# Ordering of the ScalarE Square passes over a shared PSUM scratch tile in a hand-synchronised, looped row normalisation

A Trainium2 kernel in Tile, reviewed for correctness before it was run.

## The reference

~~~python
import numpy as np
def setup_inputs():
    batch = 256
    channels = 256
    length = 4096
    return {
        "x": np.random.randn(batch, channels, length).astype(np.float32),
        "eps": np.float32(1e-5),
    }
def reference(x: np.ndarray, eps: np.float32) -> np.ndarray:
    mean = np.mean(x, axis=2, keepdims=True)
    var = np.var(x, axis=2, keepdims=True)
    return ((x - mean) / np.sqrt(var + eps)).astype(np.float32)
import numpy as _np_drawn
_drawn = setup_inputs
def setup_inputs():
    _np_drawn.random.seed(60284312)
    return _drawn()
~~~

## The kernel before

This version failed with a data race:

~~~text
RaceCondition: Single-core race (core 0)
WRITE(junk_62) without proper synchronization with prior op WRITE(junk_62) which is Activation instruction #1, but this WRITE is only synchronized with Activation instructions through #0.
Prior Instruction I-500 : ACT Activation wait:S[means]>=1 out=[dt.float32@junk_62_set:[[4096, 128], [1, 4096]], dt.float32@ss0_75_set:[[4, 128], [1, 1]]] in=[dt.float32@x0_63_set:[[16384, 128], [1, 4096]], dt.float32@nmean0_72_set:[[4, 128], [1, 1]], 1, 0] func=ActivationFunctionType.Square  update:S[own_a]++1
Current Instruction I-502 : ACT Activation wait:S[means]>=2 out=[dt.float32@junk_62_set:[[4096, 128], [1, 4096]], dt.float32@ss0_75_set+1:[[4, 128], [1, 1]]] in=[dt.float32@x0_63_set+4096:[[16384, 128], [1, 4096]], dt.float32@nmean0_72_set+1:[[4, 128], [1, 1]], 1, 0] func=ActivationFunctionType.Square  update:S[own_a]++1
~~~

~~~python
from contextlib import ExitStack
import concourse.bass as bass
import concourse.tile as tile
from concourse import bass_utils, mybir
from concourse._compat import with_exitstack
@with_exitstack
def kernel_body(
    ctx: ExitStack,
    tc: tile.TileContext,
    x: bass.AP,
    eps: bass.AP,
    out: bass.AP,
):
    nc = tc.nc
    fp32 = mybir.dt.float32
    AX = mybir.AxisListType
    AF = mybir.ActivationFunctionType
    ALU = mybir.AluOpType
    P = 128
    K = 4
    BUFS = 3
    C = 64
    x_flat = x.flatten_outer_dims()
    out_flat = out.flatten_outer_dims()
    n, d = x_flat.shape
    assert n % (P * K) == 0 and d % C == 0
    ntiles = n // (P * K)
    x_t = x_flat.rearrange("(t p k) d -> t p k d", p=P, k=K)
    out_t = out_flat.rearrange("(t p k) d -> t p k d", p=P, k=K)
    half = K // 2
    h0 = n - P * K
    x_h = x_flat[h0:n, :].rearrange("(h p k) d -> h p k d", p=P, k=half)
    out_h = out_flat[h0:n, :].rearrange("(h p k) d -> h p k d", p=P, k=half)
    pool = ctx.enter_context(tc.tile_pool(name="pool", bufs=1))
    psum = ctx.enter_context(tc.tile_pool(name="psum", bufs=1, space=bass.MemoryType.PSUM))
    eps_tile = pool.tile([P, 1], fp32)
    junk = psum.tile([P, d], fp32)
    X = [pool.tile([P, K, d], fp32, name=f"x{s}") for s in range(BUFS)]
    part = [pool.tile([P, K, C], fp32, name=f"part{s}") for s in range(BUFS)]
    nsum, nmean, ss, std, rstd, nbias = (
        [pool.tile([P, K], fp32, name=f"{name}{s}") for s in range(BUFS)]
        for name in ("nsum", "nmean", "ss", "std", "rstd", "nbias")
    )
    loaded = [nc.alloc_semaphore(f"loaded{s}") for s in range(BUFS)]
    stored = [nc.alloc_semaphore(f"stored{s}") for s in range(BUFS)]
    own_v = nc.alloc_semaphore("own_v")
    own_a = nc.alloc_semaphore("own_a")
    means = nc.alloc_semaphore("means")
    stds = nc.alloc_semaphore("stds")
    scaled = nc.alloc_semaphore("scaled")
    done = nc.alloc_semaphore("done")
    ready = nc.alloc_semaphore("ready")
    sems = loaded + stored + [own_v, own_a, means, stds, scaled, done, ready]
    def take(engine, sem, count):
        engine.wait_ge(sem, count)
        engine.sem_clear(sem)
    V, A, S = nc.vector, nc.scalar, nc.sync
    def vector_tile(s, k):
        x = X[s]
        own = 0
        def mine(instruction):
            nonlocal own
            own += 1
            return instruction.then_inc(own_v, 1)
        take(V, loaded[s], 16)
        for r in range(k):
            c = slice(r, r + 1)
            row = x[:, r, :].rearrange("p (c f) -> p c f", c=C)
            mine(V.tensor_reduce(out=part[s][:, r, :], in_=row, axis=AX.X, op=ALU.add))
            V.wait_ge(own_v, own)
            mine(V.tensor_reduce(out=nsum[s][:, c], in_=part[s][:, r, :], axis=AX.X, op=ALU.add, negate=True))
            V.wait_ge(own_v, own)
            V.tensor_scalar_mul(out=nmean[s][:, c], in0=nsum[s][:, c], scalar1=1.0 / d).then_inc(means, 1)
        for i, c in enumerate((slice(0, k - 1), slice(k - 1, k))):
            if i == 0:
                V.wait_ge(stds, 1)
            else:
                take(V, stds, 2)
            mine(V.reciprocal(out=rstd[s][:, c], in_=std[s][:, c]))
            V.wait_ge(own_v, own)
            mine(V.tensor_mul(out=nbias[s][:, c], in0=nmean[s][:, c], in1=rstd[s][:, c]))
            if i == 0:
                V.wait_ge(own_v, own)
                V.sem_inc(scaled, 1)
            else:
                take(V, own_v, own)
            for r in range(0, k - 2) if i == 0 else (k - 1,):
                c = slice(r, r + 1)
                V.tensor_scalar(
                    out=x[:, r, :], in0=x[:, r, :], scalar1=rstd[s][:, c], scalar2=nbias[s][:, c],
                    op0=ALU.mult, op1=ALU.add,
                ).then_inc(done, 1)
    def scalar_tile(s, k):
        x = X[s]
        for r in range(k):
            c = slice(r, r + 1)
            if r == k - 1:
                A.wait_ge(own_a, k - 1)
                A.activation(
                    out=std[s][:, : k - 1], in_=ss[s][:, : k - 1], func=AF.Sqrt, bias=eps_tile, scale=1.0 / d
                ).then_inc(stds, 1)
                take(A, means, k)
            else:
                A.wait_ge(means, r + 1)
            A.activation(
                out=junk, in_=x[:, r, :], func=AF.Square, bias=nmean[s][:, c], scale=1.0, accum_out=ss[s][:, c]
            ).then_inc(own_a, 1)
        take(A, own_a, k)
        c = slice(k - 1, k)
        A.activation(out=std[s][:, c], in_=ss[s][:, c], func=AF.Sqrt, bias=eps_tile, scale=1.0 / d).then_inc(stds, 1)
        c = slice(k - 2, k - 1)
        take(A, scaled, 1)
        A.activation(
            out=x[:, k - 2, :], in_=x[:, k - 2, :], func=AF.Identity, bias=nbias[s][:, c], scale=rstd[s][:, c]
        ).then_inc(done, 1)
    def store(s, k, dst):
        take(S, done, k)
        S.dma_start(out=dst, in_=X[s][:, :k, :]).then_inc(stored[s], 16)
    def load(s, k, src):
        take(S, stored[s], 16)
        S.dma_start(out=X[s][:, :k, :], in_=src).then_inc(loaded[s], 16)
    rounds = (ntiles - 4) // BUFS
    tail = [(t % BUFS, K, x_t[t], out_t[t]) for t in range(rounds * BUFS, ntiles - 1)]
    tail += [((ntiles - 1 + h) % BUFS, half, x_h[h], out_h[h]) for h in range(2)]
    with tc.tile_critical():
        with nc.Block() as block:
            @block.sync
            def _(sync):
                for s in range(BUFS):
                    S.sem_inc(stored[s], 16)
                load(0, K, x_t[0])
                load(1, K, x_t[1])
                with S.Fori(0, rounds * BUFS, BUFS) as i:
                    for s in range(BUFS):
                        store(s, K, out_t[bass.ds(i + s, 1)].rearrange("o p k d -> p (o k) d"))
                        load((s + 2) % BUFS, K, x_t[bass.ds(i + s + 2, 1)].rearrange("o p k d -> p (o k) d"))
                todo = tail[2:]
                for t, (s, k, _, dst) in enumerate(tail):
                    if t == len(tail) - 3:
                        load(*todo.pop(0)[:3])
                    store(s, k, dst)
                    if todo:
                        load(*todo.pop(0)[:3])
                for s in range(BUFS):
                    take(S, stored[s], 16)
            @block.vector
            def _(vector):
                V.memset(eps_tile, eps).then_inc(ready, 1)
                with V.Fori(0, rounds) as i:
                    for s in range(BUFS):
                        vector_tile(s, K)
                for s, k, _, _ in tail:
                    vector_tile(s, k)
            @block.scalar
            def _(scalar):
                take(A, ready, 1)
                with A.Fori(0, rounds) as i:
                    for s in range(BUFS):
                        scalar_tile(s, K)
                for s, k, _, _ in tail:
                    scalar_tile(s, k)
_INS = ['x', 'eps']
_OUTS = [((256, 256, 4096), 'float32')]
_NUMBERS = {'eps': 9.999999747378752e-06}
def kernel(**inputs):
    import numpy as _np
    import concourse.bacc as _bacc
    import concourse.tile as _tile
    from concourse import mybir as _mybir
    from concourse.bass_utils import run_bass_kernel_spmd as _run
    nc = _bacc.Bacc("TRN2", target_bir_lowering=False, num_devices=1)
    arrays, args = {}, []
    for name in _INS:
        if name in _NUMBERS:
            args.append(_NUMBERS[name])
            continue
        a = _np.ascontiguousarray(inputs[name])
        if a.dtype.kind in "iu":
            a = a.astype(_np.int64)
        arrays[f"in_{name}_dram"] = a
        args.append(nc.dram_tensor(f"in_{name}_dram", a.shape, _mybir.dt.from_np(a.dtype), kind="ExternalInput").ap())
    for i, (shape, dtype) in enumerate(_OUTS):
        dt = _mybir.dt.from_np(_np.dtype(dtype))
        args.append(nc.dram_tensor(f"out_{i}_dram", shape, dt, kind="ExternalOutput").ap())
    with _tile.TileContext(nc) as tc:
        kernel_body(tc, *args)
    r = _run(nc, [arrays], core_ids=[0])
    got = tuple(r.results[0][f"out_{i}_dram"] for i in range(len(_OUTS)))
    return got[0]
~~~

## The change

The kernel normalises 65536 rows of 4096 values, with three SBUF slots rotating between SyncE DMAs, VectorE and ScalarE. Explicit semaphores are consumed by a wait followed by a clear, so that the hardware loops can reuse them. The Square activations need only their accumulator output and dump the elementwise result into one PSUM tile, `junk`. The change makes each Square after the first wait on `own_a` for the previous one, so that successive writes of `junk` are ordered.

~~~diff
--- before.py
+++ after.py
@@ -100,8 +100,10 @@
                     out=std[s][:, : k - 1], in_=ss[s][:, : k - 1], func=AF.Sqrt, bias=eps_tile, scale=1.0 / d
                 ).then_inc(stds, 1)
                 take(A, means, k)
             else:
+                if r:
+                    A.wait_ge(own_a, r)
                 A.wait_ge(means, r + 1)
             A.activation(
                 out=junk, in_=x[:, r, :], func=AF.Square, bias=nmean[s][:, c], scale=1.0, accum_out=ss[s][:, c]
             ).then_inc(own_a, 1)
~~~

## The check

The check is the build for the chip, then a run in the instruction-level simulator with its race detector on. The run must end, and the outputs must be finite and agree with the reference within bounds. The ways it can end:

A. it passes
B. a data race: two accesses to the same memory (SBUF, PSUM or DRAM) that nothing orders, a PSUM bank conflict among them
C. a semaphore race: a wait that different increments can meet, or an increment or clear that is not ordered with a wait and can change what the wait sees
D. deadlock or hang: instructions wait on each other for ever, whether the build finds the cycle, the simulator stops, or the run times out
E. NaN or inf turns up in an output or on the way
F. wrong values: finite, but they differ from the reference by more than the check allows
G. a read of memory that was never written or still holds another tile's data, or an access out of bounds
H. the build refuses the kernel: no space, an operand or instruction that the hardware rules do not allow, or a check of the builder such as low-precision accumulation
I. the chip stops the program with an error

## The review, before the run

**`junk` (all eight PSUM banks).** Only ScalarE writes it and nothing reads it.
- Rows 1 to k-2 now pass `A.wait_ge(own_a, r)`, which covers the previous Square.
- Row k-1 already has `A.wait_ge(own_a, k - 1)`.
- Row 0 of the next tile follows `take(A, own_a, k)`.
- With k=4 the waits are 1, 2, 3, then 4 and a clear. With k=2 they are 1, then 2 and a clear.

The reported race is closed, and the new wait cannot block, because r Squares are always issued before it.

**Rows of `X[s]`.**
- ScalarE never waits on `loaded`, but each `means` increment follows VectorE's `take(V, loaded[s], 16)`.
- VectorE overwrites rows 0..k-3 after `stds` reaches 1, which follows Squares 0..k-2. It overwrites row k-1 after `stds` reaches 2, which follows every Square.
- The Identity on row k-2 follows that row's Square and `take(A, scaled, 1)`.
- A reload follows `take(S, stored[s], 16)`. Safe.

**Small tiles.** `part`, `nsum`, `rstd` and `nbias` are ordered by `own_v`: 12 increments when k=4, 8 when k=2, all taken. `ss` is ordered by `own_a` and `std` by `stds`. `nmean` reaches ScalarE through `means`, and VectorE's later `own_v` waits cover its own read. Reuse three tiles later is well separated. Safe.

**Clears of `means`, `stds`, `scaled`.**
- VectorE's next `means` increment follows `take(V, stds, 2)`, whose second increment comes after ScalarE cleared `means`.
- ScalarE's next `stds` increment needs `means` from the next tile, which VectorE sends after clearing `stds`.
- VectorE's next `scaled` needs `stds` from the next tile, which ScalarE sends after clearing `scaled`.

All three are closed handshakes. `loaded[s]` and `stored[s]` are also closed, through `done` and program order on SyncE.

**`done`.** This deserves the least trust. Each tile gives k increments: k-1 from VectorE and one from ScalarE's Identity. `take(S, done, k)` waits and then clears, and one semaphore serves all slots.

SyncE's order is store(t-1), load(t+1), store(t), load(t+2). So load(t+1) is issued before the wait and clear of `done` for tile t. VectorE's work on tile t+1 depends on `loaded` from that earlier load and on `stds` from ScalarE, and neither carries anything from SyncE's later clear.

Already at t=0, both prologue loads are issued before `take(S, done, 4)`. VectorE's first `tensor_scalar(...).then_inc(done, 1)` of tile 1 has no edge from that wait or its clear. If it landed before the clear it would be erased, and tile 1 would stop at 3 of 4.

By timing the loss should not happen. Tile 1's first increment follows three Squares of tile 1, issued after tile 0's Identity, while SyncE already sits at the wait. The four increments are also all ordered before the fifth, so the wait itself cannot be met by the wrong set. No line orders the clear before the next increment, however, and a detector that follows happens-before can object. Two engines also raise `done` without mutual order.

**Counts and tail.** rounds = (128-4)//3 = 41, so the loop covers tiles 0..122 and loads up to 124. The tail stores 123..126 and two halves, and loads 125, 126 and the halves. The extra load at index 3 takes `stored[2]` from tile 125, already issued. The final takes match one outstanding store per slot. No deadlock by count.

**Space and rules.** X takes 192 KiB per partition and `part` 3 KiB, which fits in about 208 KiB. The earlier version already built and ran its first Square, and the change adds only a wait.

**Numerics.** Centred squares, `Sqrt(ss/d + eps)`, reciprocal, then x·rstd + nbias matches the reference. `eps_tile` is ordered by `ready`. Nothing unwritten is read.

Chances: A 42%, B 6%, C 43%, D 4%, E 1%, F 1%, G 1%, H 1%, I 1%.

Forecast: C

## The result

The version failed with a semaphore race.

~~~text
SemaphoreRace: DVE (I-236) increments semaphore 111:done from 0 to 1 but is not ordered after SP (I-107), which cleared it: on hardware the increment may land before that and be discarded.
~~~

## The repair

A later version passed the same check. Against the failing version:

~~~diff
--- before.py
+++ after.py
@@ -48,9 +48,8 @@
     means = nc.alloc_semaphore("means")
     stds = nc.alloc_semaphore("stds")
     scaled = nc.alloc_semaphore("scaled")
-    done = nc.alloc_semaphore("done")
+    done = [nc.alloc_semaphore(f"done{s}") for s in range(BUFS)]
     ready = nc.alloc_semaphore("ready")
-    sems = loaded + stored + [own_v, own_a, means, stds, scaled, done, ready]
     def take(engine, sem, count):
         engine.wait_ge(sem, count)
         engine.sem_clear(sem)
@@ -89,7 +88,7 @@
                 V.tensor_scalar(
                     out=x[:, r, :], in0=x[:, r, :], scalar1=rstd[s][:, c], scalar2=nbias[s][:, c],
                     op0=ALU.mult, op1=ALU.add,
-                ).then_inc(done, 1)
+                ).then_inc(done[s], 1)
     def scalar_tile(s, k):
         x = X[s]
         for r in range(k):
@@ -114,9 +113,9 @@
         take(A, scaled, 1)
         A.activation(
             out=x[:, k - 2, :], in_=x[:, k - 2, :], func=AF.Identity, bias=nbias[s][:, c], scale=rstd[s][:, c]
-        ).then_inc(done, 1)
+        ).then_inc(done[s], 1)
     def store(s, k, dst):
-        take(S, done, k)
+        take(S, done[s], k)
         S.dma_start(out=dst, in_=X[s][:, :k, :]).then_inc(stored[s], 16)
     def load(s, k, src):
         take(S, stored[s], 16)
~~~

## Why

**The fault.** One semaphore, `done`, serves all three slots, and SyncE empties it once per tile. `store` runs `take(S, done, k)`, which is `engine.wait_ge(sem, count)` and then `engine.sem_clear(sem)`. VectorE raises it with `.then_inc(done, 1)` on `tensor_scalar` (three times per full tile), and ScalarE raises it once on the Identity. No line orders the clear for tile t before the increments of tile t+1.

**The order on SyncE.** The prologue issues `load(0, K, x_t[0])` and `load(1, K, x_t[1])`. The loop then alternates `store(s, ...)` with a load two tiles ahead. The sequence is load 0, load 1, store 0, load 2, store 1, load 3, and so on. The load of tile t+1 therefore always precedes the wait and clear for tile t.

VectorE's work on tile t+1 hangs from `take(V, loaded[s], 16)`, met by that earlier load, and from `stds`, raised by ScalarE. ScalarE's work there hangs from `means` and `scaled`, raised by VectorE. Neither path contains anything SyncE does after issuing load t+1.

The earliest such pair is in the first loop trip: the clear in tile 0's store and the first `tensor_scalar` increment of tile 1. In the loop, tile t+2 is safe from the clear of tile t, because load t+2 comes after store t in SyncE's program. There the gap is one tile wide. In the tail the second half is loaded before tile 126's store, so the clear for tile 126 is not ordered before that half's increments either.

**The message.** DVE raised `done` "from 0 to 1", so in the simulated run the clear had already happened. The tool objects because nothing made it so. It prints no trip number.

**The change under review.** `A.wait_ge(own_a, r)` orders the writes of `junk`. The data race is no longer reported, and the repair leaves this line in place. It did not create the new fault: the `done` code is the same in the earlier version. There the run stopped at the second Square into `ss0`, before any increment of `done`.

**The repair.** `done = [nc.alloc_semaphore(f"done{s}") for s in range(BUFS)]`, together with `done[s]` at both increments and in `take(S, done[s], k)`, is the cure. The next increments of `done[s]` now belong to tile t+3, and a full chain stands between:
- SyncE clears `done[s]`, then issues the store, which raises `stored[s]`.
- `load` for tile t+3 runs `take(S, stored[s], 16)` and raises `loaded[s]`.
- VectorE passes `take(V, loaded[s], 16)` before it touches the tile, and ScalarE's Identity follows through `scaled`.

That adds a real ordering rather than hiding the report. The counts still fit: 2+1+1 = 4 for k=4 and 0+1+1 = 2 for k=2. The tail keeps the slot rotation 0, 1, 2, 0, 1, 2.

Removing the `sems = ...` line changes nothing; the printed code never uses that list. Two engines still raise each `done[s]` without mutual order, and the repaired version passes, so that was not the complaint.

**Not settled.** No run shows an increment actually lost. It is also open whether the tool would have accepted the shared wait itself. That wait relies on tile t's Identity completing before ScalarE's later Squares. The first run shows that for data writes the tool does not take ScalarE program order as enough.

## On a chip

The tool says that on hardware the increment may land before the clear and be discarded, and by the code one lost count would leave SyncE's later waits short and the last store waiting for ever (not run). Timing makes this unlikely in the loop: tile t+1's first increment needs three Squares of 4096 elements queued behind tile t's Identity, about 10 µs at the per-element rate in the Trainium skill's page "ScalarE: Activation LUTs", while SyncE's clear follows its wait directly. That rests on the code and that rate; no chip run is shown.

## The review in hindsight

The review was right, and the deciding step was writing out SyncE's order and noting that "load(t+1) is issued before the wait and clear of `done` for tile t". It named the pair in the message, the clear against VectorE's first increment of the next tile.

Three details were weaker. "Tile 1 would stop at 3 of 4" stops too early. Load 2 precedes store 1, so tile 2 can run and its first increment would lift the count to 4. The shortfall would pass from tile to tile and block only the last store (not run).

"The four increments are also all ordered before the fifth" rests on ScalarE finishing its Identity before later Squares. The review did not name the wait that carries this: VectorE's `V.wait_ge(stds, 1)` in the next tile, met by a Sqrt that ScalarE issues after that Identity.

Finally, 42% for a pass was generous once the review had written that "No line orders the clear before the next increment". The timing argument behind it does not supply an ordering.

## What to carry to other kernels

For every semaphore that is waited on and then cleared, find the chain of waits that carries the clear to each other engine's next increment. Timing, and a simulated order that happens to be right, do not count as an ordering. When loads are prefetched ahead of stores, a semaphore shared by all slots can be raised for the next tile before the previous clear. One semaphore per slot closed the gap here, because the slot's own store and reload stand between the clear and every engine's next increment; check that chain for each engine. A change that removes one reported race can leave faults later in the program untouched, so trace the remaining handshakes as well.
